# A change to a kernel

A Trainium2 kernel in raw Bass. Each change is traced through the code before it is run; then its result is given, and at the end why.

## The inputs

From the reference program:

~~~python
D_MODEL = 2048
BATCH = 1
SEQ = 256
DEPTH = 2
Q_BLOCK = 128
ROPE_THETA = 500000.0
ROPE_FRACTION_DENOM = 4
NORM_EPS = 1e-6
A_HEADS = 4
A_QK_DIM = 64
A_V_DIM = 128
B_HEADS = 4
B_HEAD_DIM = 128
IDX_HEADS = 8
IDX_DIM = 64
IDX_TOPK_MAX = 256
C_HEADS = 8
C_NOPE_DIM = 128
C_ROPE_DIM = 64
C_QK_DIM = C_NOPE_DIM + C_ROPE_DIM
C_V_DIM = 128
C_KV_RANK = 512
N_BRANCHES = 3
A_OUT = A_HEADS * A_V_DIM
B_OUT = B_HEADS * B_HEAD_DIM
C_OUT = C_HEADS * C_V_DIM
MIX_WIDTH = A_OUT + B_OUT + C_OUT
IN_WIDTHS = (
    A_HEADS * 2 * A_QK_DIM,
    A_HEADS * 2 * A_QK_DIM,
    A_OUT,
    B_HEADS * B_HEAD_DIM,
    B_HEAD_DIM,
    B_HEAD_DIM,
    IDX_HEADS * IDX_DIM,
    IDX_DIM,
    IDX_HEADS,
    C_HEADS * C_QK_DIM,
    C_KV_RANK,
    C_ROPE_DIM,
    N_BRANCHES * D_MODEL,
)
IN_WIDTH = sum(IN_WIDTHS)
D_FF = ((8 * D_MODEL + 3 * 256 - 1) // (3 * 256)) * 256
kernel_name = 'hybrid_gated_diff_dsa_mla_block'
_drawn_inputs = setup_inputs
def setup_inputs(seed: int = 0) -> dict:
    key = jax.random.key(seed)
    ks = jax.random.split(key, 20)
    def nrm(k, shape, scale):
        return jax.random.normal(k, shape, jnp.float32) * scale
    def gain(k, n):
        return 1.0 + 0.02 * jax.random.normal(k, (DEPTH, n), jnp.float32)
    return {
        'x': nrm(ks[0], (BATCH, SEQ, D_MODEL), 1.0),
        'attn_norm': gain(ks[1], D_MODEL),
        'w_in': nrm(ks[2], (DEPTH, D_MODEL, IN_WIDTH), D_MODEL ** -0.5),
        'a_q_norm': gain(ks[3], A_QK_DIM),
        'a_k_norm': gain(ks[4], A_QK_DIM),
        'a_lambda': nrm(ks[5], (DEPTH, 4, A_QK_DIM), 0.1),
        'a_sub_norm': gain(ks[6], A_V_DIM),
        'b_q_norm': gain(ks[7], B_HEAD_DIM),
        'b_k_norm': gain(ks[8], B_HEAD_DIM),
        'idx_k_norm': gain(ks[9], IDX_DIM),
        'c_q_norm': gain(ks[10], C_QK_DIM),
        'c_kv_norm': gain(ks[11], C_KV_RANK),
        'w_kv_b': nrm(ks[12], (DEPTH, C_KV_RANK, C_HEADS * (C_NOPE_DIM + C_V_DIM)), C_KV_RANK ** -0.5),
        'c_k_norm': gain(ks[13], C_QK_DIM),
        'w_branch': nrm(ks[14], (DEPTH, MIX_WIDTH, D_MODEL), MIX_WIDTH ** -0.5),
        'w_out': nrm(ks[15], (DEPTH, D_MODEL, D_MODEL), D_MODEL ** -0.5),
        'ffn_norm': gain(ks[16], D_MODEL),
        'w_gate_up': nrm(ks[17], (DEPTH, D_MODEL, 2 * D_FF), D_MODEL ** -0.5),
        'w_down': nrm(ks[18], (DEPTH, D_FF, D_MODEL), D_FF ** -0.5),
    }
def setup_inputs(seed=0):
    import zlib
    import numpy as np
    out = dict(_drawn_inputs(seed))
    spreads = {}
    factors = {'attn_norm': 3.419,
     'a_q_norm': 8.0,
     'a_k_norm': 8.0,
     'a_sub_norm': 7.711,
     'b_q_norm': 8.0,
     'b_k_norm': 8.0,
     'idx_k_norm': 6.831,
     'c_q_norm': 8.0,
     'c_kv_norm': 8.0,
     'c_k_norm': 8.0,
     'ffn_norm': 2.701}
    for name, (base, spread) in spreads.items():
        noise = np.random.default_rng([zlib.crc32(name.encode()), seed]).standard_normal(out[name].shape)
        drawn = base * np.exp(spread * noise) if base else spread * noise
        out[name] = __import__('jax').numpy.asarray(drawn.astype(out[name].dtype))
    for name, factor in factors.items():
        out[name] = (out[name] * factor).astype(out[name].dtype)
    return out
~~~

## The kernel

This version passes the check below. Parts that the changes do not touch are left out, as marked.

~~~python
import math
from contextlib import ExitStack, contextmanager
import numpy as np
import concourse.bass as bass
from concourse import mybir
from concourse.alu_op_type import AluOpType as ALU
F32 = mybir.dt.float32
F32R = mybir.dt.float32r
ACT = mybir.ActivationFunctionType
AX = mybir.AxisListType.X
ds = bass.ds
P = 128
SEQ, D, DEPTH = 256, 2048, 2
NT = SEQ // P
KT = D // P
A_HEADS, A_QK, A_V = 4, 64, 128
B_HEADS, B_DIM = 4, 128
I_HEADS, I_DIM = 8, 64
C_HEADS, C_NOPE, C_ROPE, C_V, C_RANK = 8, 128, 64, 128, 512
C_QK = C_NOPE + C_ROPE
# ... lines 21 to 26 left out
AQ, AK, AV, BQ, BK, BV, IQ, IK, IW, CQ, CKV, CKR, GATES = [sum(W_COLS[:n]) for n in range(len(W_COLS) + 1)]
N = 512
KU = 2
RING = 4
# ... lines 31 to 50 left out
KEYS = 3 * P
# ... lines 52 to 55 left out
ROPE_AT = {"a": 0, "b": 2 * ROT["a"], "c": 2 * (ROT["a"] + ROT["b"])}
# ... lines 57 to 59 left out
GA, _, _, _, GSUB, GBQ, GBK, GIK, GCQ, GCK, G_W = [sum(w for _, w in GAINS[:n]) for n in range(len(GAINS) + 1)]
def rope_table():
    pos = np.arange(SEQ, dtype=np.float32)
    out = []
    for rot in ROT.values():
        half = rot // 2
        inv = (np.float32(THETA) ** (-np.arange(half, dtype=np.float32) * np.float32(2.0) / np.float32(rot)))
# ... lines 67 to 69 left out
class Steps:
    def __init__(self, eng, sem, mark):
        self.eng, self.sem, self.mark, self.base, self.n = eng, sem, mark, 0, 0
    def hold(self):
        self.eng.sem_inc(self.mark, 1)
    def __call__(self, ins, wait=True):
        self.n += 1
        ins.then_inc(self.sem, 1)
        if wait:
            self.eng.wait_ge(self.sem, self.base + self.n)
    @contextmanager
    def turn(self, i, count, stride):
# ... lines 82 to 85 left out
        self.eng.sem_inc(self.sem, stride - self.n)
        self.base, self.n = base, n + count * stride
def hybrid_trunk(nc, x, attn_norm, w_in, a_q_norm, a_k_norm, a_lambda, a_sub_norm, b_q_norm, b_k_norm,
# ... lines 89 to 92 left out
    gate_store = nc.dram_tensor("gate_store", (DEPTH * NG, P, NT * N), F32, kind="Internal").ap()
    with ExitStack() as ctx:
        def sb(name, shape, dt=F32):
            return ctx.enter_context(nc.sbuf_tensor(name, shape, dt))
        def sem(name):
            return ctx.enter_context(nc.semaphore(name))
        acc = ctx.enter_context(nc.psum_tensor("acc", [P, 8, 512], F32))
        xs = sb("xs", [P, NT, D])
        opa = [sb("opa_hi", [P, KT, SEQ], F32R), sb("opa_lo", [P, KT, SEQ], F32R)]
        opb = [sb("opb_hi", [P, KT, SEQ], F32R), sb("opb_lo", [P, KT, SEQ], F32R)]
        raw = sb("w_raw", [P, RING, KU, N])
        w_hi = sb("w_hi", [P, RING, KU, N], F32R)
        w_lo = sb("w_lo", [P, RING, KU, N], F32R)
# ... lines 106 to 108 left out
        small = sb("small", [P, 4096])
# ... lines 110 to 112 left out
        ident = sb("ident", [P, P])
        causal = sb("causal", [P, KEYS])
        gcol = sb("gcol", [P, 72])
        gnow = sb("gnow", [P, 2 * KT + 4])
# ... lines 117 to 120 left out
        root_sb = sb("root_sb", [P, 48])
        lam = sb("lam", [P, 8])
        laminit = sb("laminit", [P, DEPTH, 2])
# ... lines 124 to 136 left out
        hid_t = arena[:, 0:4 * NF * SEQ].rearrange("p (k s) -> p k s", k=4 * NF)
        lamb = small[:, 3840:4096].rearrange("p (f d) -> p f d", f=4)
        def part(a, n):
            return small[:, a:a + n]
        qk_n, qk_r = part(0, 512), part(512, 512)
        iq_t, bq_t, ik_t = part(1024, SEQ), part(1280, SEQ), part(1536, SEQ)
        ik_rows = part(1792, NT * P).rearrange("p (t n) -> p t n", t=NT)
        rope_q = part(2048, 2 * NT * C_ROPE).rearrange("p (f t n) -> p f t n", f=2, t=NT)
        qr_all = proj[:, :, IQ:IQ + C_HEADS * C_ROPE]
        kr_all = proj[:, :, AK:AK + C_HEADS * C_ROPE]
        s_sb = part(2304, 2 * KEYS).rearrange("p (m n) -> p m n", m=2)
        e_sb = part(3072, 2 * KEYS).rearrange("p (m n) -> p m n", m=2)
        bk_t = sb("bk_t", [P, SEQ])
        p_t = sb("p_t", [P, 2, KEYS])
        t_row = part(0, NT * N).rearrange("p (t n) -> p t n", t=NT)
        sg = part(1024, NT * N).rearrange("p (t n) -> p t n", t=NT)
        gg = part(2048, NT * N).rearrange("p (t n) -> p t n", t=NT)
        raw_landed = [sem(f"raw_landed{s}") for s in range(RING)]
# ... lines 155 to 164 stand in the diff
        rx_ready, rs_ready = sem("rx_ready"), sem("rs_ready")
        gnow_ready = sem("gnow_ready")
        x_t, x_hi, x_lo = sem("x_t"), sem("x_hi"), sem("x_lo")
        m_rows, m_t, m_hi, m_lo = sem("m_rows"), sem("m_t"), sem("m_hi"), sem("m_lo")
        ckv_t, ckv_hi, ckv_lo = sem("ckv_t"), sem("ckv_hi"), sem("ckv_lo")
        ao_rows, ao_t, ao_hi, ao_lo = sem("ao_rows"), sem("ao_t"), sem("ao_hi"), sem("ao_lo")
        i_staged, i_t, i_sb, i_scored, i_relu, i_summed = (sem("i_staged"), sem("i_t"), sem("i_sb"),
                                                           sem("i_scored"), sem("i_relu"), sem("i_summed"))
        lam_dots, lam_exp = sem("lam_dots"), sem("lam_exp")
        head = {h: {n: sem(f"{h}_{n}") for n in ("staged", "qk_t", "qk_sb", "scored", "maxed", "exped", "p_ready",
                                                  "p_t", "p_sb", "o_done", "o_hi", "o_out")} for h in "abc"}
        gate_saved = sem("gate_saved")
        gate_back = [sem(f"gate_back{r}") for r in range(3)]
        gate_open = sem("gate_open")
        sig_ready, h_t, h_sb, jit_hi, jit_lo = (sem("sig_ready"), sem("h_t"), sem("h_sb"), sem("jit_hi"), sem("jit_lo"))
        r_cq = rs[:, 48:64].rearrange("p (t h) -> p t h", t=NT)
        r_ao = rs[:, 64:72].rearrange("p (t h) -> p t h", t=NT)
        r_kv = rs[:, 72:74]
        block = ctx.enter_context(nc.Block())
        def units(l, blk):
            return l * (BLOCKS * UB) + blk * UB
        def lo_count(n, m):
            return n + (m + 1 + RING)
        def bank(pair, t=None, n=N):
            return acc[:, 2 * pair:2 * pair + 2, 0:n] if t is None else acc[:, 2 * pair + t, 0:n]
        @block.sync
        def _(sp):
# ... lines 192 to 195 left out
            def unit(n, m, w, l, u, col, width=N):
                slot = m % RING
                sp.wait_ge(lo_ready, lo_count(n, m - RING))
# ... lines 199 to 201 left out
            def load_x(j):
                sp.dma_start(xs[:, :, j * N:(j + 1) * N], x_rows[:, :, j * N:(j + 1) * N]).then_inc(x_ready[j], 16)
            def load_gain(l, i):
                at, (name, width) = sum(w for _, w in GAINS[:i]), GAINS[i]
                sp.dma_start(gains[:, at:at + width],
                             gain_of[name][l:l + 1, :].to_broadcast([P, width])).then_inc(gains_landed, 16)
            def load_lambda(l):
                sp.dma_start(lamb, a_lambda.rearrange("l f d -> l (f d)")[l:l + 1, :].to_broadcast([P, 4 * A_QK])
                             .rearrange("p (f d) -> p f d", f=4)).then_inc(gains_landed, 16)
            x_rows = x.rearrange("a (t p) n -> p (a t) n", p=P)
            for l in range(DEPTH):
# ... lines 213 to 258 left out
            for j in range(NC):
                sp.wait_ge(x_ready[j], 16 * (DEPTH + 1))
                sp.dma_start(out_rows[:, :, j * N:(j + 1) * N], xs[:, :, j * N:(j + 1) * N]).then_inc(stored[j], 16)
# ... lines 262 to 264 left out
        def _(pool):
            pool.memset(ident[:, :], 0.0).then_inc(pool_const, 1)
            pool.memset(causal[:, :], 0.0).then_inc(pool_const, 1)
            pool.sem_inc(lo_ready, RING)
            pool.wait_ge(pool_const, 2)
            pool.affine_select(out=ident[:, :], in_=ident[:, :], compare_op=ALU.not_equal, fill=1.0, base=0,
# ... lines 271 to 276 left out
        def _(pe):
            def unit(n, m, op, kt, pair, first, last, width=N):
                s = m % RING
# ... lines 280 to 286 left out
                for k in range(KU):
                    for t in range(NT):
                        mm = pe.matmul(bank(pair, t, width), op[0][:, kt + k, t * P:(t + 1) * P], w_lo[:, s, k, 0:width],
                                       start=False, stop=(last and k == KU - 1))
                mm.then_inc(unit_done, 1)
# ... lines 292 to 298 left out
            def rows_to_cols(b0, rows, tiles=4):
                for k in range(tiles):
                    for t in range(NT):
                        at = k * SEQ + t * P
                        mm = pe.transpose(acc[:, b0 + at // 512, at % 512:at % 512 + P],
                                          rows[:, t, k * P:(k + 1) * P], ident[:, :])
                return mm
            def scores(out, q, k, done):
                for j in range(len(q)):
                    pe.matmul(out[:, 0:P], q[j][:, 0:P], k[j][:, 0:P], start=(j == 0), stop=(j == len(q) - 1))
                for j in range(len(q)):
                    mm = pe.matmul(out[:, P:KEYS], q[j][:, P:SEQ], k[j], start=(j == 0), stop=(j == len(q) - 1))
                if done is not None:
                    mm.then_inc(done, 1)
            def probs_t(b, e, done):
                for j in range(3):
                    mm = pe.transpose(acc[:, b, j * P:(j + 1) * P], e[:, j * P:(j + 1) * P], ident[:, :])
                mm.then_inc(done, 1)
# ... lines 317 to 339 stand in the diff
                with pe.Fori(1, PROJ1 // 2) as i:
                    n = pe.snap(units(l, 0) + i * (2 * UB))
                    g = pe.snap(l * ACT_GROUPS + i * 2)
                    for e in range(2):
                        pe.wait_ge(act_emptied, g + (e + 1))
                        whole(n, e * UB, opa, e, {}, N)
                for i in range(PROJ2 // 2):
                    n = units(l, PROJ1 + i * 2)
                    g = l * ACT_GROUPS + PROJ1 + i * 2
                    h = l * PROJ2 + i * 2
                    for e in range(2):
                        pe.wait_ge(act_emptied, g + (e + 1))
                        last = i * 2 + e == PROJ2 - 1
                        def ckv_cols():
                            pe.wait_ge(act_emptied, l * ACT_GROUPS + (2 + PROJ1 + 2))
                            pe.wait_ge(i_sb, h + e)
                            rows_to_cols(4, proj[:, :, CKV:CKV + C_RANK]).then_inc(ckv_t, 1)
                        def pair_t():
                            if last:
                                pe.wait_ge(ckv_lo, l + 1)
                            if h + e == l * PROJ2:
                                pe.wait_ge(i_staged, l + 1)
                                for t in range(NT):
                                    pe.transpose(acc[:, 4, SEQ + t * P:SEQ + (t + 1) * P], ik_rows[:, t], ident[:, :])
                                    pe.transpose(acc[:, 5, t * P:(t + 1) * P], proj[:, t, BK:BK + P], ident[:, :])
                            at = IQ + (i * 2 + e) * P
                            for t in range(NT):
                                mm = pe.transpose(acc[:, 4, t * P:(t + 1) * P], proj[:, t, at:at + P], ident[:, :])
                            mm.then_inc(i_t, 1)
# ... lines 369 to 374 left out
                        whole(n, e * UB, opa, e, {4: pair_t, 5: pair_scores} | ({1: ckv_cols} if last else {}),
                              N if i or e else STUB)
                A = head["a"]
                for i in range(A_HEADS // 2):
# ... lines 379 to 381 left out
                    for e in range(2):
                        pe.wait_ge(act_emptied, g + (e + 1))
                        def a_t():
                            pe.wait_ge(A["staged"], l + 1)
                            for m, at in enumerate((AQ, AK)):
                                for t in range(NT):
                                    mm = pe.transpose(acc[:, 4, m * SEQ + t * P:m * SEQ + (t + 1) * P],
                                                      proj[:, t, at + (i * 2 + e) * P:at + (i * 2 + e + 1) * P],
                                                      ident[:, :])
                            mm.then_inc(A["qk_t"], 1)
                        def a_scores():
                            pe.wait_ge(A["qk_sb"], h + (e + 1))
                            for m in range(2):
                                r = slice(64 * m, 64 * m + 64)
                                scores(acc[:, 5 + m, 0:KEYS], [qk_n[r, 0:SEQ]], [qk_n[r, SEQ:2 * SEQ]],
# ... lines 397 to 400 left out
                        def a_out():
# ... lines 402 to 404 left out
                            at = AV + (i * 2 + e) * A_V
                            v_rows = proj[:, :, at:at + A_V]
                            pe.matmul(acc[:, 7, 0:P], pt[:, 0:P], v_rows[:, 0], start=True, stop=True)
                            pe.matmul(acc[:, 7, P:SEQ], pt[:, P:SEQ], v_rows[:, 0], start=True, stop=False)
                            pe.matmul(acc[:, 7, P:SEQ], pt[:, SEQ:KEYS], v_rows[:, 1], start=False,
                                      stop=True).then_inc(A["o_done"], 1)
                        whole(n, e * UB, opa, e, {1: a_t, 2: a_scores, 5: a_p_t, 6: a_out})
# ... lines 412 to 419 left out
                for i in range(C_HEADS // 2):
# ... lines 421 to 424 left out
                    for e in range(2):
                        pe.wait_ge(act_emptied, g + (e + 1))
                        hc = i * 2 + e
                        def c_t():
                            pe.wait_ge(C["staged"], h + (e + 1))
                            for t in range(NT):
                                cq = CQ + hc * C_QK + C_ROPE
                                if e == 0:
                                    pe.transpose(acc[:, 5, t * P:(t + 1) * P], qr_all[:, t, i * P:(i + 1) * P], ident[:, :])
                                    pe.transpose(acc[:, 5, SEQ + t * P:SEQ + (t + 1) * P],
                                                 kr_all[:, t, i * P:(i + 1) * P], ident[:, :])
                                pe.transpose(acc[:, 4, t * P:(t + 1) * P], proj[:, t, cq:cq + C_NOPE], ident[:, :])
                                mm = pe.transpose(acc[:, 4, SEQ + t * P:SEQ + (t + 1) * P], kv[:, t, hc, 0:C_NOPE],
                                                  ident[:, :])
                            mm.then_inc(C["qk_t"], 1)
# ... lines 440 to 451 left out
                        def b_t():
                            at = BQ + i * B_DIM
                            for t in range(NT):
                                mm = pe.transpose(acc[:, 5, t * P:(t + 1) * P], proj[:, t, at:at + B_DIM], ident[:, :])
                            mm.then_inc(B["qk_t"], 1)
# ... lines 457 to 498 left out
                def x_cols(j):
                    pe.wait_ge(dve_emptied, l * DVE_GROUPS + (CREDIT + V_OUT + j + 1))
                    pe.wait_ge(x_lo, l * (2 * NC) + (NC + j))
                    rows_to_cols(4, xs[:, :, j * N:(j + 1) * N]).then_inc(x_t, 1)
                for j in range(NC):
# ... lines 504 to 517 left out
                    whole(units(l, B_OUT + j), 0, opa, j % 2, {1: last_merged} if j == 0 else {1: next_x}, N, need_m)
# ... lines 519 to 522 left out
                def need_ff(m):
                    if m == 0:
                        pe.wait_ge(x_lo, l * (2 * NC) + (2 * NC - 1))
                    if m == 6:
                        pe.wait_ge(x_lo, l * (2 * NC) + 2 * NC)
# ... lines 528 to 539 left out
                def down(n, m0, kk, value, first, last, after={}):
                    pe.wait_ge(jit_lo, value)
                    for c in range(NC):
# ... lines 543 to 546 left out
                        for u in range(2):
                            unit(n, m0 + 2 * c + u, opa, JIT + 4 * (kk % 2) + KU * u, c, first and u == 0, last and u == 1)
# ... lines 549 to 555 left out
                next_x = {4: lambda: first_x_cols(l + 1, 0), 5: lambda: first_x_cols(l + 1, 1),
                          7: lambda: first_x_cols(l + 1, 2)}
                for e in range(2):
                    down(units(l, BLOCKS - 2 + e), 0, 1 + e, l * NF + (NF - 1 + e), False, e == 1,
                         next_x if e == 1 and l + 1 < DEPTH else {})
        @block.scalar
        def _(act):
            def copy(out, in_, scale=1.0):
                return act.activation(out, in_, ACT.Copy, scale=scale)
            def hi(n, nq, m):
                s = m % RING
                act.wait_ge(raw_landed[s], nq + 16 * (m // RING + 1))
                act.wait_ge(unit_done, n + (m + 1))
                copy(w_hi[:, s], raw[:, s]).then_inc(hi_ready, 1)
            def through(n, nq, m0, after, units_=UB):
                for m in range(UB):
                    if m < units_:
                        hi(n, nq, m0 + m + RING)
# ... lines 574 to 576 left out
                n, q = units(l, blk), l * (BLOCKS * UB * 4) + blk * UB * 4
                if i is None:
                    return n, q
                return act.snap(n + i * (per * UB)), act.snap(q + i * (per * UB * 4))
            def done(n, m):
                act.wait_ge(unit_done, n + (RING + m + 1))
            def root(value, v, r):
                act.wait_ge(var_ready, value)
                act.activation(r, v, ACT.Sqrt).then_inc(root_ready, 1)
            def split_hi(value, t_sem, dst, b0, gain, h_sem):
                act.wait_ge(t_sem, value)
                src = acc[:, b0:b0 + 2, :].rearrange("p b (k s) -> p (b k) s", s=SEQ)
                if gain is None:
                    copy(dst, src).then_inc(h_sem, 1)
                    return
                for k in range(4):
                    ins = copy(dst[:, k], src[:, k], gain[:, k:k + 1])
                ins.then_inc(h_sem, 1)
# ... lines 595 to 615 stand in the diff
                if l == 0:
                    first_x_hi(2)
                    hi(n, nq, 3)
                    first_x_hi(3)
                else:
                    hi(n, nq, 3)
                    first_x_hi(2)
                def leave_proj(n, m, pair, col, width=N):
                    done(n, m)
                    act.wait_ge(rx_ready, l * 2 + 1)
                    for t in range(NT):
                        ins = copy(proj[:, t, ds(col, width)], bank(pair, t, width), rx[:, t:t + 1])
                    ins.then_inc(act_emptied, 1)
                through(n, nq, 0, {1: lambda n: first_x_hi(3)} if l else {})
                through(n, nq, UB, {0: lambda n: root(l * ROOTS + 1, stats[:, 0:2], root_sb[:, 0:2]),
                                    2: lambda n: leave_proj(n, 7, 0, 0),
                                    7: lambda n: leave_proj(n, UB + 7, 1, N)})
                with act.Fori(1, PROJ1 // 2) as i:
# ... lines 634 to 636 left out
                root(l * ROOTS + 2, stats[:, 0:44], root_sb[:, 0:44])
                for i in range(PROJ2 // 2):
                    n, nq = bases(l, PROJ1 + i * 2)
                    h = l * PROJ2 + i * 2
                    for e in range(2):
                        def pair_sb(n):
                            act.wait_ge(i_t, h + (e + 1))
                            if h + e == l * PROJ2:
                                copy(ik_t, acc[:, 4, SEQ:2 * SEQ])
                                copy(bk_t[:, :], acc[:, 5, 0:SEQ])
                            copy(iq_t, acc[:, 4, 0:SEQ]).then_inc(i_sb, 1)
# ... lines 648 to 653 left out
                        def ckv_split(n):
                            split_hi(l + 1, ckv_t, opb[0][:, 0:4], 4, gnow[:, 2 * KT:2 * KT + 4], ckv_hi)
# ... lines 656 to 659 left out
                def save_gate(n, m, e, value, chunk, saved):
                    done(n, m)
                    act.wait_ge(gate_saved, saved)
                    for t in range(NT):
                        ins = copy(nat[:, t], bank(e, t), rx[:, t:t + 1])
                    ins.then_inc(act_emptied, 1)
                    act.wait_ge(act_emptied, value)
                    act.dma_start(gate_store[ds(chunk, 1)].rearrange("a p n -> p (a n)"),
                                  nat.rearrange("p t n -> p (t n)")).then_inc(gate_saved, 16)
                def exps(S, value, maps):
                    act.wait_ge(S["maxed"], value)
                    for m in maps:
                        for t, (a, b) in enumerate(SEG):
                            ins = act.activation(e_sb[:, m, a:b], s_sb[:, m, a:b], ACT.Exp, bias=nmax[:, m, t:t + 1],
                                                 accum_out=sums[:, m, t:t + 1])
                    ins.then_inc(S["exped"], 1)
                A, B, C = head["a"], head["b"], head["c"]
                for i in range(A_HEADS // 2):
                    n, nq = bases(l, B_A + i * 2)
                    h = l * A_HEADS + i * 2
                    for e in range(2):
                        def a_qk_sb(n):
                            act.wait_ge(A["qk_t"], h + (e + 1))
                            copy(qk_n, acc[:, 4, :]).then_inc(A["qk_sb"], 1)
                        def a_p_sb(n):
                            act.wait_ge(A["p_t"], h + (e + 1))
                            copy(p_t[:, 0], acc[:, 4, 0:KEYS]).then_inc(A["p_sb"], 1)
                        def a_o(n):
                            act.wait_ge(A["o_done"], h + (e + 1))
                            copy(proj[:, :, ds(AQ + i * (2 * A_V) + e * A_V, A_V)],
                                 acc[:, 7, 0:SEQ].rearrange("p (t n) -> p t n", t=NT)).then_inc(A["o_out"], 1)
# ... lines 691 to 699 left out
                def leave_kv(m):
                    j = m // 2
                    done(n, m)
                    copy(kv_rows[:, :, j * N:(j + 1) * N], bank(j % 2)).then_inc(act_emptied, 1)
                through(n, nq, 0, {m: (lambda n, m=m: leave_kv(m)) for m in (1, 3, 5, 7)} |
                        {6: lambda n: root(l * ROOTS + 3, stats[:, 0:34], root_sb[:, 0:34])})
                for i in range(C_HEADS // 2):
# ... lines 707 to 709 left out
                    for e in range(2):
                        def c_qk_sb(n):
                            act.wait_ge(C["qk_t"], h + (e + 1))
                            if e == 0:
                                copy(qk_r, acc[:, 5, :])
                            copy(qk_n, acc[:, 4, :]).then_inc(C["qk_sb"], 1)
                        def c_exps(n):
                            exps(C, h + (e + 1), (0,))
                        def b_sb(n):
                            if e == 0:
                                act.wait_ge(B["qk_t"], hb + 1)
                                copy(bq_t[:, :], acc[:, 5, 0:SEQ]).then_inc(B["qk_sb"], 1)
                            else:
                                act.wait_ge(B["p_t"], hb + 1)
                                copy(p_t[:, 1], acc[:, 5, 0:KEYS]).then_inc(B["p_sb"], 1)
                        def c_p_sb(n):
# ... lines 726 to 729 left out
                            copy(p_t[:, 0, SEQ:KEYS], acc[:, 4, SEQ:KEYS], r_kv[:, 1:2]).then_inc(C["p_sb"], 1)
                        def b_exps(n):
                            exps(B, hb + 1, (1,))
                        def b_o(n):
                            act.wait_ge(B["o_done"], hb + 1)
                            copy(opb[0][:, ds(i + A_HEADS, 1), :].rearrange("p a s -> p (a s)"),
                                 acc[:, 5, 0:SEQ]).then_inc(B["o_hi"], 1)
                        def c_o(n):
                            act.wait_ge(C["o_done"], h + (e + 1))
                            copy(opb[0][:, ds(i * 2 + (A_HEADS + B_HEADS + e), 1), :].rearrange("p a s -> p (a s)"),
                                 acc[:, 7, 0:SEQ]).then_inc(C["o_hi"], 1)
# ... lines 741 to 810 left out
                def sigmoids(n, m, value):
                    done(n, m)
                    act.wait_ge(dve_emptied, value)
                    for t in range(NT):
                        ins = act.activation(sg[:, t], bank(0, t), ACT.Sigmoid, scale=rx[:, 2 + t:3 + t])
                    ins.then_inc(sig_ready, 1)
# ... lines 817 to 833 left out
                def jit(value, kk, slot):
                    act.wait_ge(h_sb, value)
                    copy(opa[0][:, JIT + 4 * slot:JIT + 4 * slot + 4], hid_t[:, ds(kk * 4, 4)]).then_inc(jit_hi, 1)
# ... lines 837 to 852 left out
        def _(dve):
            step = Steps(dve, dve_step, dve_mark)
            def wait(s, v):
                dve.wait_ge(s, v)
            def tt(out, a, b, op):
                return dve.tensor_tensor(out, a, b, op)
            def bc(ap, n):
                return ap.unsqueeze(3).to_broadcast([P, ap.shape[1], ap.shape[2], n])
            def over(ap, h):
                return ap.unsqueeze(2).to_broadcast([P, ap.shape[1], h, ap.shape[2]])
            def gain(at, d, h):
                return gains[:, at:at + d].unsqueeze(1).unsqueeze(1).to_broadcast([P, NT, h, d])
            def heads(ap, h):
                return ap.rearrange("p t (h d) -> p t h d", h=h)
            def squares(src, dst):
                h, d = src.shape[2], src.shape[3]
                v = tmp[:, 0:NT * h * d].rearrange("p (t h d) -> p t h d", t=NT, h=h)
                step(tt(v, src, src, ALU.mult))
                step(dve.tensor_reduce(dst, v, AX, ALU.add))
            def rope(X, h, rot, at):
                half = rot // 2
                ta = tmp[:, 0:NT * h * rot].rearrange("p (t h d) -> p t h d", t=NT, h=h)
                tb = tmp[:, 512:512 + NT * h * rot].rearrange("p (t h d) -> p t h d", t=NT, h=h)
                cc, ss = rope_sb[:, :, at:at + rot], rope_sb[:, :, at + rot:at + 2 * rot]
                step(tt(ta, X[:, :, :, 0:rot], over(cc, h), ALU.mult), False)
                step(tt(tb[:, :, :, 0:half], X[:, :, :, half:rot], over(ss[:, :, 0:half], h), ALU.mult), False)
                step(tt(tb[:, :, :, half:rot], X[:, :, :, 0:half], over(ss[:, :, half:rot], h), ALU.mult))
# ... lines 880 to 882 left out
            def reciprocal_roots(value, a, b, out, ready):
                v, r, y, z = stats[:, a:b], root_sb[:, a:b], tmp[:, 0:b - a], tmp[:, 64:64 + b - a]
                wait(root_ready, value)
# ... lines 886 to 889 left out
                tt(out, y, z, ALU.mult).then_inc(ready, 1)
            def chunk_squares(j):
                v = tmp[:, 0:NT * N].rearrange("p (t n) -> p t n", t=NT)
                c = xs[:, :, j * N:(j + 1) * N]
                step(tt(v, c, c, ALU.mult))
                step(dve.tensor_reduce(xsq[:, :, j], v, AX, ALU.add))
            def row_factors(l, which, value):
                step(dve.tensor_reduce(stats[:, 0:NT], xsq[:, :, :], AX, ALU.add))
                mean(0, NT, D).then_inc(var_ready, 1)
                wait(var_ready, value)
                reciprocal_roots(value, 0, NT, rx[:, 2 * which:2 * which + 2], rx_ready)
                wait(rx_ready, l * 2 + which + 1)
            def split_lo(value, h_sem, hi_, lo_, b0, gain_, l_sem):
                wait(h_sem, value)
                src = acc[:, b0:b0 + 2, :].rearrange("p b (k s) -> p (b k) s", s=SEQ)
                if gain_ is None:
                    tt(lo_, src, hi_.bitcast(F32), ALU.subtract).then_inc(l_sem, 1)
                    return
                for k in range(4):
                    ins = dve.scalar_tensor_tensor(lo_[:, k], src[:, k], gain_[:, k:k + 1], hi_[:, k].bitcast(F32),
                                                   ALU.mult, ALU.subtract)
                ins.then_inc(l_sem, 1)
            def softmax_in(S, value, b0, maps, scale, mask):
                m0, m1 = maps[0], maps[-1] + 1
                k = m1 - m0
                wait(S["scored"], value)
                step(dve.scalar_tensor_tensor(s_sb[:, m0:m1], acc[:, b0:b0 + k, 0:KEYS], scale,
                                              mask.unsqueeze(1).to_broadcast([P, k, KEYS]), ALU.mult, ALU.add))
                for t, (a, b) in enumerate(SEG):
                    ins = dve.tensor_reduce(nmax[:, m0:m1, t], s_sb[:, m0:m1, a:b], AX, ALU.max, negate=True)
                    if t == 0:
                        step(ins, False)
                ins.then_inc(S["maxed"], 1)
            def softmax_out(S, value, m):
                wait(S["exped"], value)
                step(dve.reciprocal(rsum[:, m], sums[:, m]))
                for t, (a, b) in enumerate(SEG):
                    ins = dve.tensor_scalar(e_sb[:, m, a:b], e_sb[:, m, a:b], rsum[:, m, t:t + 1], None, ALU.mult)
                    if t == 0:
                        step(ins, False)
                ins.then_inc(S["p_ready"], 1)
            def lo(n, m):
                s = m % RING
                wait(hi_ready, n + (m + 1))
                tt(w_lo[:, s], raw[:, s], w_hi[:, s].bitcast(F32), ALU.subtract).then_inc(lo_ready, 1)
            def through(n, m0, after, units_=UB, before={}):
                for m in range(UB):
                    for f in before.get(m, ()):
                        f()
                    if m < units_:
                        lo(n, m0 + m + RING)
                    for f in after.get(m, ()):
                        f()
            for l_ in range(DEPTH):
                init = 0.8 - 0.6 * math.exp(-0.3 * l_)
                step(dve.memset(laminit[:, l_, 0:1], init), False)
                step(dve.memset(laminit[:, l_, 1:2], 1.0 - init))
            dve.sem_inc(dve_emptied, CREDIT)
            dve.sem_inc(gains_free, 1)
            dve.sem_inc(i_summed, 1)
            dve.sem_inc(head["a"]["o_out"], 1)
            dve.sem_inc(head["b"]["o_out"], 1)
# ... lines 952 to 958 stand in the diff
                wait(unit_done, units(l, BLOCKS - 1) + (RING + 2 * j + 2))
                c = slice(j * N, (j + 1) * N)
                tt(xs[:, :, c], xs[:, :, c], bank(j), ALU.add).then_inc(dve_emptied, 1)
                wait(dve_emptied, l * DVE_GROUPS + (CREDIT + V_DN + j + 1))
# ... lines 963 to 980 stand in the diff
                    first_x_lo(2)
                else:
                    first_x_lo(2)
                    lo(units(l, 0), 3)
                    first_x_lo(3)
                def lambdas():
                    wait(gains_landed, (l + 1) * (16 * (len(GAINS) + 1)))
                    wait(rope_landed, 16)
                    dots = tmp[:, 0:2 * A_QK].rearrange("p (f d) -> p f d", f=2)
                    step(tt(dots, lamb[:, 0::2], lamb[:, 1::2], ALU.mult))
                    dve.tensor_reduce(lam[:, 0:2], dots, AX, ALU.add).then_inc(lam_dots, 1)
                    step(dve.tensor_scalar(gains[:, GSUB:GSUB + A_V], gains[:, GSUB:GSUB + A_V],
                                           laminit[:, l, 1:2], None, ALU.mult))
                def latent_tables():
                    half, at = C_ROPE // 2, ROPE_AT["c"]
                    cc, ss = rope_sb[:, :, at:at + C_ROPE], rope_sb[:, :, at + C_ROPE:at + 2 * C_ROPE]
                    def g(a, n):
                        return gains[:, GCQ + a:GCQ + a + n].unsqueeze(1).to_broadcast([P, NT, n])
                    step(tt(rope_q[:, 0], cc, g(0, C_ROPE), ALU.mult), False)
                    step(tt(rope_q[:, 1, :, 0:half], ss[:, :, 0:half], g(half, half), ALU.mult), False)
                    step(tt(rope_q[:, 1, :, half:], ss[:, :, half:], g(0, half), ALU.mult), False)
                    nope = slice(GCK + C_ROPE, GCK + C_QK)
                    step(tt(gains[:, nope], gains[:, nope], gains[:, GCQ + C_ROPE:GCQ + C_QK], ALU.mult))
                def projected(block):
                    wait(act_emptied, l * ACT_GROUPS + (2 + block + 1))
                s_a = stats[:, 0:32].rearrange("p (t h) -> p t h", t=NT)
                def projected_squares(col, src, h, dst):
                    projected(col // N)
                    squares(heads(src, h), dst)
                through(units(l, 0), 0, {2 * j + 1: [lambda j=j: chunk_squares(j)] for j in range(NC)}, UB,
                        {2: [lambda: first_x_lo(3)]} if l else {})
# ... lines 1012 to 1024 left out
                wait(var_ready, l * ROOTS + 2)
                reciprocal_roots(l * ROOTS + 2, 0, 44, rs[:, 0:44], rs_ready)
                wait(rs_ready, l * 3 + 1)
# ... lines 1028 to 1031 left out
                def normed(X, h, d, r, g, rot, at):
                    step(tt(X, X, bc(r, d), ALU.mult))
                    step(tt(X, X, g, ALU.mult))
                    rope(X, h, rot, at)
# ... lines 1036 to 1055 left out
                for i in range(PROJ2):
                    n = units(l, PROJ1 + i)
                    def norm_a():
                        a4 = heads(proj[:, :, ds(AQ + i * (4 * A_QK), 4 * A_QK)], 4)
                        g4 = gains[:, ds(GA + i * A_QK, A_QK)].unsqueeze(1).unsqueeze(1).to_broadcast([P, NT, 4, A_QK])
                        normed(a4, 4, A_QK, r_a[:, :, ds(i * 4, 4)], g4, ROT["a"], ROPE_AT["a"])
                    def norm_b():
                        b1 = heads(proj[:, :, ds(BQ + i * B_DIM, B_DIM)], 1)
                        normed(b1, 1, B_DIM, r_bq[:, :, ds(i, 1)], gain(GBQ, B_DIM, 1), ROT["b"], ROPE_AT["b"])
                    def pair_sums():
                        wait(i_relu, l * PROJ2 + i + 1)
                        for m in range(2):
                            for t, (a, b) in enumerate(SEG):
                                ins = dve.scalar_tensor_tensor(score_i[:, a:b], s_sb[:, m, a:b],
                                                               iws[:, t, ds(i * 2 + m, 1)], score_i[:, a:b],
                                                               ALU.mult, ALU.add)
                                if (m, t) != (1, 1):
                                    step(ins, (m, t) == (0, 1))
                        ins.then_inc(i_summed, 1)
                        wait(i_summed, l * PROJ2 + i + 2)
                    def ckv_split():
                        split_lo(l + 1, ckv_hi, opb[0][:, 0:4], opb[1][:, 0:4], 4, gnow[:, 2 * KT:2 * KT + 4], ckv_lo)
                    before, after = {7: [pair_sums]}, {2: [norm_a], 3: [norm_b]}
                    if i == 0:
                        after[0] = [index_rows, norm_bk, lambda: dve.sem_inc(i_staged, 1), index_weights]
# ... lines 1081 to 1083 left out
                    if i == PROJ2 - 1:
                        before[2] = [ckv_split]
                        after[3].append(lambda: dve.sem_inc(A["staged"], 1))
                    through(n, 0, after, UB, before)
                step(tt(score_i[:, :], score_i[:, :], causal[:, :], ALU.add))
                wait(lam_exp, l + 1)
# ... lines 1090 to 1096 left out
                def ao_squares(i):
                    wait(A["o_out"], l * A_HEADS + i + 2)
# ... lines 1099 to 1102 left out
                for i in range(A_HEADS):
                    h = l * A_HEADS + i
                    n = units(l, B_A + i)
                    def cq_squares():
                        at = CQ + i * (2 * C_QK)
                        squares(heads(proj[:, :, at:at + 2 * C_QK], 2), s_cq[:, :, i * 2:i * 2 + 2])
                    def q_rope():
                        half, at = C_ROPE // 2, CQ + i * (2 * C_QK)
# ... lines 1111 to 1120 left out
                    def a_probs():
                        wait(A["exped"], h + 1)
# ... lines 1123 to 1126 left out
                        for t, (a, b) in enumerate(SEG):
                            ins = dve.scalar_tensor_tensor(e_sb[:, 0, a:b], e_sb[:, 0, a:b], rsum[:, 0, t:t + 1],
# ... lines 1129 to 1131 left out
                        ins.then_inc(A["p_ready"], 1)
# ... lines 1133 to 1152 left out
                def k_squares(j):
                    wait(act_emptied, l * ACT_GROUPS + (2 + G_KV + j + 1))
                    squares(kv[:, :, 2 * j:2 * j + 2, 0:C_NOPE], s_ck[j // 2][:, :, j % 2 * 2:j % 2 * 2 + 2])
                def k_means(b):
# ... lines 1157 to 1160 left out
                    wait(var_ready, l * ROOTS + 3 + b)
                def k_roots(b):
                    a, z = ((0, 34), (34, 42))[b]
                    reciprocal_roots(l * ROOTS + 3 + b, a, z, rs[:, 48 + a:48 + z], rs_ready)
                    wait(rs_ready, l * 3 + 2 + b)
# ... lines 1166 to 1170 left out
                def stage_k(hc):
                    for t in range(NT):
                        k = kv[:, t, hc, 0:C_NOPE]
                        ins = dve.scalar_tensor_tensor(k, k, rck[:, t, hc:hc + 1], gains[:, GCK + C_ROPE:GCK + C_QK],
# ... lines 1175 to 1177 left out
                    ins.then_inc(C["staged"], 1)
# ... lines 1179 to 1181 left out
                for hc in range(C_HEADS):
                    i, e = hc // 2, hc % 2
                    h, hb = l * C_HEADS + hc, l * B_HEADS + i
                    def c_in():
                        wait(C["scored"], h + 1)
# ... lines 1187 to 1189 left out
                        for t, (a, b) in enumerate(SEG):
                            ins = dve.tensor_reduce(nmax[:, 0, t:t + 1], s_sb[:, 0, a:b], AX, ALU.max, negate=True)
                            if t == 0:
                                step(ins, False)
                        ins.then_inc(C["maxed"], 1)
                    def out_lo(S, value, b, kt):
                        wait(S["o_hi"], value)
# ... lines 1197 to 1219 left out
                    if hc == C_HEADS - 1:
                        after[7] = [lambda: dve.sem_inc(gains_free, 1), lambda: dve.sem_inc(ao_rows, 1), lambda: c_lo(hc)]
                    through(units(l, B_C + hc), 0, after, UB, before)
                m_ = nat[:, :, :]
                def merge_part(j, n, e0, r, piece):
                    pair, last = ((0, 1), (3, 5), (1, 7))[r]
                    wait(unit_done, n + (RING + last + 1))
                    wait(gate_open, l * (NC * 3) + j * 3 + (r + 1))
                    gate = gates[:, ds(piece, 1)].rearrange("p k (t n) -> p (k t) n", t=NT)
                    tt(t_row if r else m_, bank(pair), gate, ALU.mult).then_inc(dve_emptied, 1)
                    wait(dve_emptied, e0 + (CREDIT + r + 1))
# ... lines 1231 to 1247 left out
                def x_chunk(j):
                    wait(unit_done, units(l, B_OUT + j) + (RING + UB))
                    c = slice(j * N, (j + 1) * N)
                    tt(xs[:, :, c], xs[:, :, c], bank(j % 2), ALU.add).then_inc(dve_emptied, 1)
                    wait(dve_emptied, l * DVE_GROUPS + (CREDIT + V_OUT + j + 1))
# ... lines 1253 to 1260 left out
                def gate_part(j):
                    wait(sig_ready, l * NF + j + 1)
                    for t in range(NT):
                        ins = dve.scalar_tensor_tensor(gg[:, t], bank(0, t), rx[:, 2 + t:3 + t], sg[:, t],
# ... lines 1265 to 1267 left out
                    ins.then_inc(dve_emptied, 1)
                    wait(dve_emptied, l * DVE_GROUPS + j * 2 + (CREDIT + V_FF + 1))
                def up_part(j, n):
                    wait(unit_done, n + (RING + 2 * UB))
                    wait(h_sb, l * NF + j + 1)
                    for t in range(NT):
                        ins = dve.scalar_tensor_tensor(nat[:, t], bank(1, t), rx[:, 2 + t:3 + t], gg[:, t],
# ... lines 1275 to 1277 left out
                    ins.then_inc(dve_emptied, 1)
                def jit(value, kk, slot):
                    wait(jit_hi, value)
                    s = slice(JIT + 4 * slot, JIT + 4 * slot + 4)
                    tt(opa[1][:, s], hid_t[:, ds(kk * 4, 4)], opa[0][:, s].bitcast(F32), ALU.subtract).then_inc(jit_lo, 1)
# ... lines 1283 to 1294 left out
                through(units(l, B_DN), 0, {
                    3: [lambda: dve.tensor_copy(gnow[:, 0:KT], gcol[:, ds(l * KT + KT, KT)]).then_inc(gnow_ready, 1)]})
# ... lines 1297 to 1308 left out
def kernel(**inputs):
# ... lines 1310 to 1320 left out
    shape = (1, SEQ, D)
# ... lines 1322 to 1325 left out
~~~

## The check

Each version is built for the chip and then run in the instruction-level simulator with its race detector on. The run must end, and the outputs must be finite and agree with the reference within bounds. A version can fail by a data race, a semaphore race, a deadlock, NaN or inf, wrong values, a read of memory that it has not written, or a refusal by the build. The simulator fills memory that was never written with NaN and refuses most reads of bytes that still belong to an earlier tile.

## Change 1, to the kernel above

~~~diff
--- before.py
+++ after.py
@@ -155,10 +155,11 @@
         hi_ready, unit_done = sem("hi_ready"), sem("unit_done")
         lo_ready = sem("lo_ready")
         act_emptied, dve_emptied = sem("act_emptied"), sem("dve_emptied")
-        const_landed, gains_landed = sem("const_landed"), sem("gains_landed")
+        attn_landed, const_landed, gains_landed = sem("attn_landed"), sem("const_landed"), sem("gains_landed")
         stored = [sem(f"stored{j}") for j in range(NC)]
         x_ready = [sem(f"x_ready{j}") for j in range(NC)]
         rope_landed = sem("rope_landed")
+        half_t, half_hi, half_lo, gcol_out = sem("half_t"), sem("half_hi"), sem("half_lo"), sem("gcol_out")
         pool_const, gcol_t, gains_free = sem("pool_const"), sem("gcol_t"), sem("gains_free")
         dve_step, dve_mark = sem("dve_step"), sem("dve_mark")
         var_ready, root_ready = sem("var_ready"), sem("root_ready")
@@ -317,23 +318,43 @@
             def out_t(b, v, pt, done):
                 pe.matmul(acc[:, b, 0:SEQ], v[:, 0], pt[:, 0:SEQ], start=True, stop=False)
                 pe.matmul(acc[:, b, P:SEQ], v[:, 1], pt[:, SEQ:KEYS], start=False, stop=True).then_inc(done, 1)
+            pe.sem_inc(unit_done, RING)
             pe.wait_ge(pool_const, 5)
-            pe.wait_ge(const_landed, 16 * 3)
-            pe.transpose(acc[:, 7, 0:72], small[0:72, 0:P], ident[0:72, 0:72]).then_inc(gcol_t, 1)
-            pe.sem_inc(unit_done, RING)
+            pe.wait_ge(attn_landed, 16)
+            pe.transpose(acc[:, 7, 0:DEPTH * KT], small[0:DEPTH * KT, 0:P],
+                         ident[0:DEPTH * KT, 0:DEPTH * KT]).then_inc(gcol_t, 1)
+            def other_norms():
+                pe.wait_ge(const_landed, 16 * 2)
+                pe.wait_ge(gnow_ready, 1)
+                pe.transpose(acc[:, 7, 0:72], small[0:72, 0:P], ident[0:72, 0:72]).then_inc(gcol_t, 1)
+            def first_half(half):
+                for k in (0, 1) if half == 0 else (2, 3):
+                    for t in range(NT):
+                        at = k * SEQ + t * P
+                        mm = pe.transpose(acc[:, at // 512, at % 512:at % 512 + P], xs[:, t, k * P:(k + 1) * P], ident[:, :])
+                mm.then_inc(half_t if half == 0 else x_t, 1)
             def first_x_cols(l, j):
                 pe.wait_ge(x_ready[j], l * 16 + 16)
                 rows_to_cols(2 * j, xs[:, :, j * N:(j + 1) * N]).then_inc(x_t, 1)
             for l in range(DEPTH):
                 def need_x(m):
-                    if m % 2 == 0:
+                    if l == 0 and m == 0:
+                        pe.wait_ge(half_lo, 1)
+                    elif l == 0 and m == 1:
+                        pe.wait_ge(x_lo, 1)
+                    elif m % 2 == 0:
                         pe.wait_ge(x_lo, l * (2 * NC) + (m // 2 + 1))
+                def second_x():
+                    first_x_cols(0, 1)
+                    other_norms()
+                def last_x():
+                    pe.wait_ge(gcol_out, 1)
+                    first_x_cols(0, 3)
                 if l == 0:
-                    first_x_cols(0, 0)
-                    first_x_cols(0, 1)
-                    pe.wait_ge(gnow_ready, 1)
-                rest = {0: lambda: first_x_cols(0, 2), 2: lambda: first_x_cols(0, 3)} if l == 0 else \
-                    {1: lambda: first_x_cols(l, 3)}
+                    pe.wait_ge(x_ready[0], 16)
+                    first_half(0)
+                    first_half(1)
+                rest = {0: second_x, 1: lambda: first_x_cols(0, 2), 3: last_x} if l == 0 else {1: lambda: first_x_cols(l, 3)}
                 for e in range(2):
                     pe.wait_ge(act_emptied, l * ACT_GROUPS + (e + 1))
                     whole(units(l, 0), e * UB, opa, e, rest if e == 0 else {}, N, need_x if e == 0 else None)
@@ -595,21 +616,32 @@
             row = 0
             for g in (attn_norm, ffn_norm, c_kv_norm):
                 rows = g.rearrange("l (k p) -> (l k) p", p=P)
-                act.dma_start(small[row:row + rows.shape[0], 0:P], rows).then_inc(const_landed, 16)
+                act.dma_start(small[row:row + rows.shape[0], 0:P], rows).then_inc(const_landed if row else attn_landed, 16)
                 row += rows.shape[0]
             act.dma_start(rope_sb[:, :, :], rope_tab.rearrange("(t p) n -> p t n", p=P)).then_inc(rope_landed, 16)
             act.sem_inc(act_emptied, 2)
             act.wait_ge(pool_const, 5)
             act.sem_inc(m_lo, 1)
             act.sem_inc(h_sb, 1)
+            copy(root_sb[:, 47:48], ident[:, 0:1])
             for l in range(DEPTH):
                 n, nq = bases(l, 0)
                 def first_x_hi(j):
                     split_hi(l * (2 * NC) + (j + 1), x_t, opa[0][:, 4 * j:4 * j + 4], 2 * j,
                              gnow[:, 4 * j:4 * j + 4], x_hi)
-                hi(n, nq, 0)
                 act.wait_ge(gnow_ready, l + 1)
-                first_x_hi(0)
+                if l == 0:
+                    src = acc[:, 0:2, :].rearrange("p b (k s) -> p (b k) s", s=SEQ)
+                    act.wait_ge(half_t, 1)
+                    copy(opa[0][:, 0], src[:, 0], gnow[:, 0:1])
+                    copy(opa[0][:, 1], src[:, 1], gnow[:, 1:2]).then_inc(half_hi, 1)
+                    hi(n, nq, 0)
+                    act.wait_ge(x_t, 1)
+                    copy(opa[0][:, 2], src[:, 2], gnow[:, 2:3])
+                    copy(opa[0][:, 3], src[:, 3], gnow[:, 3:4]).then_inc(x_hi, 1)
+                else:
+                    hi(n, nq, 0)
+                    first_x_hi(0)
                 hi(n, nq, 1)
                 first_x_hi(1)
                 hi(n, nq, 2)
@@ -952,7 +984,7 @@
             dve.sem_inc(head["c"]["o_out"], 1)
             dve.sem_inc(gate_saved, 16)
             wait(gcol_t, 1)
-            step(dve.tensor_copy(gcol[:, :], acc[:, 7, 0:72]))
+            step(dve.tensor_copy(gcol[:, 0:DEPTH * KT], acc[:, 7, 0:DEPTH * KT]))
             dve.tensor_copy(gnow[:, 0:KT], gcol[:, 0:KT]).then_inc(gnow_ready, 1)
             wait(pool_const, 5)
             def x_done(l, j):
@@ -963,18 +995,34 @@
                 dve.sem_inc(x_ready[j], 16)
             for l in range(DEPTH):
                 A, B, C = head["a"], head["b"], head["c"]
-                step(dve.tensor_copy(gnow[:, KT:2 * KT], gcol[:, ds(l * KT + DEPTH * KT, KT)]), False)
-                step(dve.tensor_copy(gnow[:, 2 * KT:], gcol[:, ds(l * 4 + 2 * DEPTH * KT, 4)]))
+                def other_gains():
+                    if l == 0:
+                        wait(gcol_t, 2)
+                        step(dve.tensor_copy(gcol[:, DEPTH * KT:], acc[:, 7, DEPTH * KT:72]))
+                        dve.sem_inc(gcol_out, 1)
+                    step(dve.tensor_copy(gnow[:, KT:2 * KT], gcol[:, (DEPTH + l) * KT:(DEPTH + l + 1) * KT]), False)
+                    step(dve.tensor_copy(gnow[:, 2 * KT:], gcol[:, 2 * DEPTH * KT + l * 4:2 * DEPTH * KT + l * 4 + 4]))
                 def first_x_lo(j):
                     split_lo(l * (2 * NC) + (j + 1), x_hi, opa[0][:, 4 * j:4 * j + 4], opa[1][:, 4 * j:4 * j + 4],
                              2 * j, gnow[:, 4 * j:4 * j + 4], x_lo)
-                lo(units(l, 0), 0)
-                first_x_lo(0)
-                if l:
+                if l == 0:
+                    src = acc[:, 0:2, :].rearrange("p b (k s) -> p (b k) s", s=SEQ)
+                    for half, ready, done in ((0, half_hi, half_lo), (2, x_hi, x_lo)):
+                        wait(ready, 1)
+                        for k in (half, half + 1):
+                            ins = dve.scalar_tensor_tensor(opa[1][:, k], src[:, k], gnow[:, k:k + 1],
+                                                           opa[0][:, k].bitcast(F32), ALU.mult, ALU.subtract)
+                        ins.then_inc(done, 1)
+                        if half == 0:
+                            lo(0, 0)
+                else:
+                    lo(units(l, 0), 0)
+                    first_x_lo(0)
                     x_done(l - 1, 2)
                 lo(units(l, 0), 1)
                 first_x_lo(1)
                 lo(units(l, 0), 2)
+                other_gains()
                 if l:
                     x_done(l - 1, 3)
                     lo(units(l, 0), 3)
~~~

### Trace

1. Hunks in order.
   - Semaphores: adds `attn_landed`, `half_t`, `half_hi`, `half_lo`, `gcol_out`.
   - PE prologue: `unit_done` is raised first. A 32-column gain transpose goes into bank 7. `other_norms` does the 72-column one later. `first_half` transposes x chunk 0 in two halves into banks 0 and 1. `need_x` and `rest` are rearranged.
   - ACT prologue: the attn DMA signals `attn_landed`, a dummy copy writes `root_sb[:, 47:48]`, and for l == 0 `opa[0][:, 0:4]` is filled in two halves around `hi(n, nq, 0)`.
   - DVE prologue: only `gcol[:, 0:32]` is copied at first.
   - DVE layer head: `other_gains` moves after `lo(units(l, 0), 2)`, and for l == 0 chunk 0's low part is done in two halves around `lo(0, 0)`.

2. Gain loads. The three DMAs start at row 0, 32 and 64 of `small`. `const_landed if row else attn_landed` gives attn_norm 16 on `attn_landed`, and the other two together 32 on `const_landed`. PE waits `attn_landed` 16 before reading `small[0:32, 0:P]`, and `const_landed` 16 * 2 before reading `small[0:72, 0:P]`. Both are full counts, which the Trainium skill's DMA page says is the only value meaning all data landed. Closed.

3. Does the second gain transpose overwrite bank 7 while DVE reads it? DVE copies `gcol[:, 0:32]` under `step` (which waits), then writes `gnow` with `gnow_ready` 1. `other_norms` waits `gnow_ready` 1 before its write, so the read is over. DVE then waits `gcol_t` 2, copies columns 32 to 71 and raises `gcol_out`. `last_x` waits `gcol_out` 1 before `rows_to_cols(6, ...)` writes banks 6 and 7. Ordered.

4. Does `root_sb[:, 47:48]` disturb anyone? The printed roots write columns 0 to 43 at most. `ident` is waited for by `pool_const` 5 on the same queue. It is harmless.

5. Counts of `x_t` and `x_hi`. `first_half(0)` raises `half_t`; `first_half(1)` raises `x_t` to 1; chunks 1, 2 and 3 raise it to 2, 3 and 4. ACT waits `half_t` 1, `x_t` 1, then `first_x_hi(j)` waits j + 1. `x_hi` reaches 1 after k = 2, 3, and DVE waits `x_hi` 1 before its second half. `x_lo` ends chunk 0 at 1, as layer 1's base of 8 needs after four chunks per norm, two norms. Counts agree.

6. Can the new waits form a cycle? PE unit 0 needs `half_lo`, hi 0 and lo 0, all issued by ACT and DVE without needing unit 0. After unit 0 comes `second_x`, which needs `const_landed` and `gnow_ready`. Unit 1 needs `x_lo` 1; ACT `first_x_hi(1)` needs `x_t` 2 from `second_x`. Unit 2 needs `x_lo` 2. `first_x_cols(0, 2)` follows unit 1, `last_x` follows unit 3, and `other_gains` stands after `lo(units(l, 0), 2)`, needing only `gcol_t` 2. ACT `first_x_hi(3)` follows hi 3, which unit 3 needs, and DVE does lo 3 before `first_x_lo(3)`. No cycle.

7. Banks of the halves. In `first_half`, at = k * 256 + t * 128, bank at // 512. k = 0 gives at 0, 128 and k = 1 gives 256, 384: all bank 0. k = 2, 3 give 512 to 896: all bank 1. On ACT and DVE, `src[:, 2]` and `src[:, 3]` of `acc[:, 0:2, :]` are bank 1. So half 0 leaves bank 0 and half 1 leaves bank 1. PE writing bank 1 while ACT reads bank 0 is a different bank.

8. Where does the first product go? `whole(units(l, 0), e * UB, opa, e, ...)` with e = 0, and ACT empties it with `leave_proj(n, 7, 0, 0)`, that is `bank(0, t)`. `bank(pair, t)` is `acc[:, 2 * pair + t, 0:n]`: t = 0 is bank 0 and t = 1 is bank 1, at the full width of 512 columns. Each unit runs `for t in range(NT)`, so unit 0 writes both banks, although it consumes only k-tiles 0 and 1 of `opa`.

9. What must hold before unit 0? Previously `need_x(0)` waited `x_lo` 1, which came after ACT and DVE had both read all four tiles in banks 0 and 1. Now `if l == 0 and m == 0: pe.wait_ge(half_lo, 1)`. `half_lo` rises after DVE's k = 0, 1, which covers bank 0 only. Reads of bank 1 still to come are ACT's `copy(opa[0][:, 2], src[:, 2], ...)` and `src[:, 3]`, placed after `hi(n, nq, 0)`, and DVE's k = 2, 3 after `wait(x_hi, 1)`.

10. Does another wait of unit 0 cover them? The unit's head is left out; its operands need hi 0 and lo 0. Hi 0 is issued on ACT before the copies of k = 2, 3, and `lo(0, 0)` on DVE before the second half. Neither carries the bank 1 reads. `act_emptied` 1 is met by `act.sem_inc(act_emptied, 2)` in the prologue. The wait that does cover them, `x_lo` 1, stands at m = 1, after unit 0's matmuls.

11. Consequence in time. Once hi 0 and `half_lo` have arrived, PE may run unit 0's t = 1 matmul into bank 1 while ACT copies `src[:, 2]` and DVE later reads it. The PSUM page of the Trainium skill says a TensorE write and another engine's access on one bank and quadrant must be kept apart by semaphore and raise a collision, with no arbitration. Even without overlap, the transposed x in bank 1 would be overwritten by partial sums, so k-tiles 2 and 3 of `opa` would be wrong.

12. Remaining places. For l = 1 the `else` arms keep `x_lo` based waits. `other_gains` for l = 1 rewrites `gnow[:, KT:]` a few instructions later than before, ahead of the later phases. Nothing else stands out.

13. Weighing. The missing order on bank 1 between PE's first unit and the ACT and DVE reads of half 1 exists on every schedule, whichever side happens to arrive first. Wrong values would only be its consequence, and the race detector would be expected to report it first. The forecast is a data race on PSUM bank 1.

Verdict before the run: it fails with a data race (chance of passing: 4 in 100).

### Result

The version failed with a data race.

~~~text
PsumBankConflict: PSUM bank conflict (core 0): PE WRITE(acc) and the earlier Activation READ(acc) both use PSUM bank 1, partitions 0-31, and nothing orders them: the earlier instruction is Activation instruction #10 and engine PE is only synchronized with Activation instructions through #8.
Prior Instruction I-11714 : ACT Activation out=[dt.float32r@opa_hi_set+768:[[4096, 128], [1, 256]]] in=[dt.float32@acc_set+768:[[4096, 128], [1, 256]], 0, dt.float32@gnow_set+3:[[36, 128], [1, 1]], 0] func=ActivationFunctionType.Copy  update:S[x_hi]++1
Current Instruction I-2175 :  PE Matmult out=[dt.float32@acc_set+512:[[4096, 128], [1, 512]]] in=[dt.float32r@w_hi_set:[[4096, 128], [1, 512]], dt.float32r@opa_hi_set+128:[[4096, 128], [1, 128]]] start_tensor_calc=True stop_tensor_calc=False tile_size=(128, 128) tile_position=(0, 0) 
~~~

## Trying a fix

Steps 8 to 11 found it. The Matmult at `acc_set+512` is unit 0's first `t = 1` product; Activation #10 reads `acc_set+768` with `gnow_set+3`, tile 3. PE is synchronized through #8, `hi(n, nq, 0)`. Moving half 1 to bank 6 keeps the early start.

~~~diff
--- before.py
+++ after.py
@@ -332,5 +332,5 @@
                     for t in range(NT):
                         at = k * SEQ + t * P
-                        mm = pe.transpose(acc[:, at // 512, at % 512:at % 512 + P], xs[:, t, k * P:(k + 1) * P], ident[:, :])
+                        mm = pe.transpose(acc[:, 6 * half, at % 512:at % 512 + P], xs[:, t, k * P:(k + 1) * P], ident[:, :])
                 mm.then_inc(half_t if half == 0 else x_t, 1)
             def first_x_cols(l, j):
@@ -638,6 +638,6 @@
                     hi(n, nq, 0)
                     act.wait_ge(x_t, 1)
-                    copy(opa[0][:, 2], src[:, 2], gnow[:, 2:3])
-                    copy(opa[0][:, 3], src[:, 3], gnow[:, 3:4]).then_inc(x_hi, 1)
+                    copy(opa[0][:, 2], acc[:, 6, 0:SEQ], gnow[:, 2:3])
+                    copy(opa[0][:, 3], acc[:, 6, SEQ:2 * SEQ], gnow[:, 3:4]).then_inc(x_hi, 1)
                 else:
                     hi(n, nq, 0)
@@ -1007,9 +1007,9 @@
                              2 * j, gnow[:, 4 * j:4 * j + 4], x_lo)
                 if l == 0:
-                    src = acc[:, 0:2, :].rearrange("p b (k s) -> p (b k) s", s=SEQ)
                     for half, ready, done in ((0, half_hi, half_lo), (2, x_hi, x_lo)):
                         wait(ready, 1)
                         for k in (half, half + 1):
-                            ins = dve.scalar_tensor_tensor(opa[1][:, k], src[:, k], gnow[:, k:k + 1],
+                            part_x = acc[:, 3 * half, (k - half) * SEQ:(k - half + 1) * SEQ]
+                            ins = dve.scalar_tensor_tensor(opa[1][:, k], part_x, gnow[:, k:k + 1],
                                                            opa[0][:, k].bitcast(F32), ALU.mult, ALU.subtract)
                         ins.then_inc(done, 1)
~~~

Unit 0 writes banks 0 and 1: `half_lo` covers all reads of bank 0, and bank 1 then has no earlier user. Bank 6 is next written by `last_x`, after unit 1 has waited for `x_lo` 1, which follows both readers; the gain transposes keep bank 7. No count changes. The remaining risk is an order in left-out lines, or a second fault of the moved gains that this race hid. Chance of passing: 88 in 100.

The patched version passed the check.

The run confirms that the halves in banks 0 and 6 pass the check; the patched version was not run on a chip. The patch cures the fault and adds no order: unit 0 still starts on `half_lo`, so nothing of the change is given up. No run tested the three hunks singly. The forecast's order of `last_x` after unit 1 leans on the left-out body of `whole`. No other printed place needs mending.

## Why change 1 failed

The deciding rule, from the Trainium skill's PSUM page, is that TensorE and another engine on one bank and quadrant need a semaphore between them.

In the base kernel `need_x(0)` waited for `x_lo` 1, after both engines had read all four tiles.

A chip would be harmed: a collision if they overlap, or overwritten x if the matmul comes first.

The trace in hindsight. Steps 8 to 11 decided it, and they hold. Step 10 rested on the unit's left-out head; the message settles that doubt, since no wait there orders PE after the late ACT reads. Step 6 rested on left-out lines of `whole` for where `rest` runs; the patched version, which keeps those waits, ran to its end.

The DVE reads of k = 2 and 3 in bank 1 that steps 9 and 11 name have the same gap, but the message does not name that pair. In the patched version they too are in bank 6.

To carry over. When a wait is split so that a matmul may start on half of its staged operand, check which PSUM banks that matmul writes, for every row tile, against the banks from which the other half is still to be read.
